# A change to a kernel

A Trainium2 kernel in Tile. Each change is traced through the code before it is run; then its result is given, and at the end why.

## The inputs

From the reference program:

~~~python
D_MODEL = 1024
BATCH = 1
SEQ = 2048
DEPTH = 1
HGRN_KDIM = 128
HGRN_VDIM = 128
HGRN_HEADS = D_MODEL // HGRN_KDIM
HGRN_WIDTH = HGRN_HEADS * HGRN_KDIM
GLA_CHUNK = 64
SG_CHUNK = 128
SG_GROUP_CH = 128
SG_GROUPS = D_MODEL // SG_GROUP_CH
SG_WIDTH = SG_GROUPS * SG_GROUP_CH
IN_SPLITS = (HGRN_WIDTH, HGRN_WIDTH, HGRN_WIDTH, HGRN_WIDTH, HGRN_WIDTH,
             SG_WIDTH, SG_WIDTH, SG_WIDTH, D_MODEL, D_MODEL)
IN_WIDTH = 5 * HGRN_WIDTH + 3 * SG_WIDTH + 2 * D_MODEL
RMS_EPS = 1e-6
LN_EPS = 1e-5
LB_FLOOR = 1e-20
kernel_name = "hgrn2_spatial_gating_hybrid_encoder"
_drawn_inputs = setup_inputs
def setup_inputs(seed: int = 0) -> dict:
    key = jax.random.key(seed)
    ks = jax.random.split(key, 16)
    f32 = jnp.float32
    x = jax.random.normal(ks[0], (BATCH, SEQ, D_MODEL), f32)
    norm_w = 1.0 + 0.05 * jax.random.normal(ks[1], (DEPTH, D_MODEL), f32)
    w_in = jax.random.normal(ks[2], (DEPTH, D_MODEL, IN_WIDTH), f32) * D_MODEL ** -0.5
    lower_bounds = 0.1 * jax.random.normal(ks[3], (DEPTH, 2, HGRN_WIDTH), f32)
    gnorm_w = 1.0 + 0.05 * jax.random.normal(ks[4], (DEPTH, HGRN_VDIM), f32)
    ln_w = 1.0 + 0.05 * jax.random.normal(ks[5], (DEPTH, SG_WIDTH), f32)
    ln_b = 0.02 * jax.random.normal(ks[6], (DEPTH, SG_WIDTH), f32)
    w_s = jax.random.normal(ks[7], (DEPTH, SG_GROUPS, SG_CHUNK, SG_CHUNK), f32) * SG_CHUNK ** -0.5
    b_s = 1.0 + 0.1 * jax.random.normal(ks[8], (DEPTH, SG_GROUPS, SG_CHUNK), f32)
    w_proj_a = jax.random.normal(ks[9], (DEPTH, HGRN_WIDTH, D_MODEL), f32) * HGRN_WIDTH ** -0.5
    w_proj_b = jax.random.normal(ks[10], (DEPTH, SG_WIDTH, D_MODEL), f32) * SG_WIDTH ** -0.5
    w_out = jax.random.normal(ks[11], (DEPTH, D_MODEL, D_MODEL), f32) * D_MODEL ** -0.5
    final_norm_w = 1.0 + 0.05 * jax.random.normal(ks[12], (D_MODEL,), f32)
    return {"x": x, "norm_w": norm_w, "w_in": w_in, "lower_bounds": lower_bounds,
            "gnorm_w": gnorm_w, "ln_w": ln_w, "ln_b": ln_b, "w_s": w_s, "b_s": b_s,
            "w_proj_a": w_proj_a, "w_proj_b": w_proj_b, "w_out": w_out,
            "final_norm_w": final_norm_w}
def setup_inputs(seed=0):
    import zlib
    import numpy as np
    out = dict(_drawn_inputs(seed))
    spreads = {}
    factors = {'gnorm_w': 3.749, 'ln_w': 5.637, 'ln_b': 26.586, 'b_s': 3.136}
    for name, (base, spread) in spreads.items():
        noise = np.random.default_rng([zlib.crc32(name.encode()), seed]).standard_normal(out[name].shape)
        drawn = base * np.exp(spread * noise) if base else spread * noise
        out[name] = __import__('jax').numpy.asarray(drawn.astype(out[name].dtype))
    for name, factor in factors.items():
        out[name] = (out[name] * factor).astype(out[name].dtype)
    return out
~~~

## The kernel

This version passes the check below. Parts that the changes do not touch are left out, as marked.

~~~python
# ... lines 1 to 3 stand in the diff
import concourse.tile as tile
from concourse import mybir
from concourse._compat import with_exitstack
from concourse.masks import make_identity, make_lower_triangular, make_upper_triangular
F32 = mybir.dt.float32
F16 = mybir.dt.float16
BF16 = mybir.dt.bfloat16
I32 = mybir.dt.int32
AF = mybir.ActivationFunctionType
ALU = mybir.AluOpType
AX = mybir.AxisListType
PSUM = bass.MemoryType.PSUM
DRAM = bass.MemoryType.DRAM
P = 128
T = 2048
D = 1024
KT = D // P
H = 8
NT = T // P
NSEG = 4
SEG = 512
U = 256
NP = T // U
RMS_EPS = 1e-6
LN_EPS = 1e-5
LB_FLOOR = 1e-20
C_Q, C_FF, C_FB, C_I, C_GA, C_U, C_V, C_GB, C_MA, C_MB = (1024 * i for i in range(10))
BIG = 2.0 ** 50
F_MIN = 1e-35
# ... lines 33 to 37 left out
class Trunk:
# ... lines 39 to 45 left out
    def consts(self):
        nc, tc, ctx = self.nc, self.tc, self.ctx
        c = self.c = ctx.enter_context(tc.tile_pool(name="consts", bufs=1))
        self.sm = ctx.enter_context(tc.tile_pool(name="small", bufs=4))
        self.dram = ctx.enter_context(tc.tile_pool(name="scratch", bufs=1, space=DRAM))
# ... lines 51 to 59 left out
    def scale_x(self):
# ... lines 61 to 63 left out
        with tc.tile_pool(name="ctmp", bufs=1) as ct:
            nwt = ct.tile([P, KT], F32, name="nwt")
            nc.sync.dma_start(out=nwt, in_=self.nw.rearrange("(p k) -> p k", k=KT))
# ... lines 67 to 79 left out
    def decays(self):
# ... lines 81 to 83 left out
        self.lnw, self.lnb = (c.tile([P, KT], F32, name=n) for n in ("lnw", "lnb"))
        nc.sync.dma_start(out=self.lnw, in_=self.ln_w)
        nc.sync.dma_start(out=self.lnb, in_=self.ln_b)
        with tc.tile_pool(name="ctmp", bufs=1) as ct:
            lbt = ct.tile([P, 2, H], F32, name="lbt")
            nc.sync.dma_start(out=lbt, in_=self.lower_bounds)
            e = ct.tile([P, 2, H], F32, name="lbe")
            nc.vector.tensor_tensor(out=e, in0=lbt, in1=lbt, op=ALU.subtract)
            nc.scalar.activation(out=e, in_=e, func=AF.Exp)
            r = ct.tile([P, 2, H], F32, name="lbr")
            nc.vector.reciprocal(out=r, in_=e)
            nc.vector.tensor_tensor(out=e, in0=e, in1=r, op=ALU.mult)
            nc.vector.tensor_tensor(out=e, in0=e, in1=e, op=ALU.subtract)
            self.fa = c.tile([P, 2, H], F32, name="fa")
            nc.vector.tensor_scalar(out=self.fa, in0=e, scalar1=LB_FLOOR, scalar2=None, op0=ALU.max)
            self.fb = c.tile([P, 2, H], F32, name="fb")
            nc.vector.tensor_scalar(out=self.fb, in0=e, scalar1=-1.0, scalar2=1.0, op0=ALU.mult, op1=ALU.add)
            self.fbs = c.tile([P, 2, H], F32, name="fbs")
            nc.vector.tensor_scalar(out=self.fbs, in0=self.fb, scalar1=1.0 / BIG, scalar2=None, op0=ALU.mult)
    def pow2(self, s, inv, ss, room=0):
        nc = self.nc
        t = self.sm.tile([P, 1], F32, name="p2t")
        nc.vector.tensor_scalar(out=t, in0=ss, scalar1=1e-36, scalar2=None, op0=ALU.max)
        nc.vector.tensor_scalar(out=t.bitcast(I32), in0=t.bitcast(I32), scalar1=0x7F000000, scalar2=1,
                                op0=ALU.bitwise_and, op1=ALU.logical_shift_right)
        nc.vector.tensor_scalar(out=inv, in0=t, scalar1=2.0 ** (64 - 15 + room), scalar2=None,
                                op0=ALU.mult)
        nc.vector.reciprocal(out=s, in_=inv)
    def plan(self):
        w, U4 = self.w_in, range(4)
        todo = []
        for hp in U4:
            todo += [(w, c + U * hp) for c in (C_I, C_Q, C_FF, C_FB)]
        todo += [(w, C_V, 2), (w, C_V + 2 * U, 2)]
# ... lines 118 to 124 stand in the diff
    def step(self, most=2):
        if self.made and callable(self.made[-1][1]):
            self.made[-1] = self.made[-1][0], self.made[-1][1]()
        if self.todo and len(self.made) < most:
            self.made.append((self.todo[0], self.load(*self.todo.pop(0))))
    def load(self, w, c0, width=1):
        halves = self.halves(w, c0, width)
        for _ in range(width):
            next(halves)
        return lambda: next(halves)
    def halves(self, w, c0, width):
        nc, sm = self.nc, self.sm
        K, N = KT // width, width * U
        got = []
        for i in range(width):
            raw = self.wu.tile([P, K, N], F32, name="wraw", tag="wsplit")
            wt = None if got else self.wu.tile([P, 2, K, N], F16, name="wsplit")
            nc.sync.dma_start(out=raw, in_=w[i * K * P:(i + 1) * K * P, c0:c0 + N].rearrange("(k p) n -> p k n", p=P))
            ss = sm.tile([P, 2], F32, name="wss")
            junk = wt[:, 1] if wt is not None else got[0][1][:, 0]
            for h in range(2):
                ks = slice(h * K // 2, (h + 1) * K // 2)
                nc.scalar.activation(out=junk[:, ks], in_=raw[:, ks], func=AF.Square, accum_out=ss[:, h:h + 1])
            sb = sm.tile([P, 2], BF16, name="wsb")
            nc.gpsimd.tensor_copy(out=sb, in_=ss)
            got.append((raw, wt, sb))
            yield
        pb = self.pg.tile([P, 1], F32, name="misc")
        for i, (_, _, sb) in enumerate(got):
            for h in range(2):
                nc.tensor.matmul(pb, self.ones16, sb[:, h:h + 1], start=not (i or h), stop=(i == width - 1 and h == 1))
        s = sm.tile([P, 1], F32, name="ws")
        inv = sm.tile([P, 1], F32, name="winv")
        self.pow2(s, inv, pb)
        us = sm.tile([P, 1], F32, name="wus", bufs=12)
        nc.vector.tensor_tensor(out=us, in0=inv, in1=self.isx, op=ALU.mult)
        out = []
        for raw, wt, _ in got:
            if wt is None:
                wt = self.wu.tile([P, 2, K, N], F16, name="wsplit")
            for h in range(2):
                ks = slice(h * K // 2, (h + 1) * K // 2)
                nc.scalar.activation(out=wt[:, 0, ks], in_=raw[:, ks], func=AF.Copy, scale=s)
            nc.vector.scalar_tensor_tensor(out=wt[:, 1].rearrange("p k n -> p (k n)"),
                                           in0=raw.rearrange("p k n -> p (k n)"), scalar=s,
                                           in1=wt[:, 0].rearrange("p k n -> p (k n)"),
                                           op0=ALU.mult, op1=ALU.subtract)
            out.append(wt)
        yield (out if width > 1 else out[0]), us
    def mm3(self, ps, lh, ll, rh, rl):
        nc = self.nc
        for k in range(KT):
# ... lines 177 to 194 stand in the diff
        xt = self.xT[b]
        self.mm3(ps, lambda k: wt[:, 0, k, cs], lambda k: wt[:, 1, k, cs],
                 lambda k: xt[:, 0, k, :], lambda k: xt[:, 1, k, :])
    def proj_tm(self, ps, wt, pr):
        for j in range(2):
            t = 2 * pr + j
            xt, ts = self.xT[t // 4], slice((t % 4) * P, (t % 4) * P + P)
            self.mm3(ps[:, j, :], lambda k: xt[:, 0, k, ts], lambda k: xt[:, 1, k, ts],
                     lambda k: wt[:, 0, k, :], lambda k: wt[:, 1, k, :])
    def proj_wide(self, ps, ws, xt, ts):
        self.mm3(ps, lambda k: xt[:, 0, k, ts], lambda k: xt[:, 1, k, ts],
                 lambda k: ws[2 * k // KT][:, 0, k % (KT // 2), :], lambda k: ws[2 * k // KT][:, 1, k % (KT // 2), :])
    def x_load(self, t):
        xt = self.xp.tile([P, D], F32, name="xt")
        self.nc.sync.dma_start(out=xt, in_=self.x[t * P:(t + 1) * P, :])
        return xt
    def x_tile(self, b, j, nwb, xt):
        nc, sm = self.nc, self.sm
        dst, ts = self.xT[b], slice(j * P, j * P + P)
        ss = sm.tile([P, 1], F32, name="xss", tag="ss")
        nc.scalar.activation(out=dst[:, 1, :, ts], in_=xt.rearrange("p (k t) -> p k t", t=P), func=AF.Square,
                             accum_out=ss)
        rstd = self.rstd(ss, D)
        for i in range(2):
            ks, xh = slice(4 * i, 4 * i + 4), xt[:, i * SEG:(i + 1) * SEG]
            nc.vector.scalar_tensor_tensor(out=xh, in0=xh, scalar=rstd, in1=nwb[i], op0=ALU.mult, op1=ALU.mult)
            pt = self.pk.tile([P, 4, P], F32, name="xps", tag=("sc", "pk", "pu", "po")[(2 * j + i) % 4],
                              bufs=2 if (2 * j + i) % 4 == 0 else 1)
            for k in range(4):
                nc.tensor.transpose(pt[:, k, :], xh[:, k * P:(k + 1) * P], self.ident)
            nc.scalar.activation(out=dst[:, 0, ks, ts], in_=pt, func=AF.Copy, scale=self.sx)
# ... lines 226 to 237 left out
    def phase1(self):
        nc, tc = self.nc, self.tc
        with ExitStack() as es:
            E = es.enter_context
# ... lines 242 to 244 left out
            self.gof = E(tc.tile_pool(name="g_of", bufs=5, **R))
# ... lines 246 to 248 left out
            self.pk = E(tc.tile_pool(name="p_k", bufs=1, space=PSUM))
            self.xT = [self.xTp.tile([P, 2, KT, SEG], F16, name="xT", tag="xT") for b in range(NSEG)]
            qs, vt, nwb = [None] * NSEG, [None] * NSEG, []
            with tc.tile_pool(name="xp", bufs=3) as self.xp:
                first = [self.x_load(0)]
                self.scale_x()
                with tc.high_priority(40):
                    wi = self.load(*self.todo[0])
                for i in range(2):
                    t = self.gat.tile([P, SEG], F32, name="nwb", tag="at")
                    nc.sync.dma_start(out=t, in_=self.nw[i * SEG:(i + 1) * SEG].partition_broadcast(P))
                    nwb.append(t)
                for b in range(NSEG):
                    for j in range(4):
                        self.x_tile(b, j, nwb, first.pop() if first else self.x_load(4 * b + j))
                        if j == 1 and b == 0:
                            with tc.high_priority(40):
                                self.made.append((self.todo.pop(0), wi()))
                                wi = self.unit(self.w_in, C_I, ahead=0)
                                vt[0] = self.v_seg(0, *wi, range(1))
                        elif j % 2:
                            vt[b] = self.v_seg(b, *wi, range(j // 2, j // 2 + 1), vt[b])
                    if b == 0:
                        wq = self.unit(self.w_in, C_Q, ahead=0)
                    qs[b] = self.q_seg(0, 0, b, *wq)
            self.gs = E(tc.tile_pool(name="g_s", bufs=10))
            self.decays()
            self.wd1, self.df, self.mask = [], [], []
            for d in range(2):
                w1 = c1.tile([P, SEG], F32, name=f"wd1_{d}")
                nc.gpsimd.memset(w1, 0.0)
                nc.gpsimd.memset(w1[:, (63 if d == 0 else 0)::64], BIG)
                self.wd1.append(w1)
                f1 = c1.tile([P, SEG], F32, name=f"df_{d}")
                nc.gpsimd.memset(f1, 0.0)
                self.df.append(f1)
# ... lines 285 to 300 stand in the diff
                    of[s] = scores[0], self.gof.tile([P, 4, P], F32, name="of")
                begin = state if s != (0 if d == 0 else NSEG - 1) else None
                def go():
                    nonlocal state
# ... lines 305 to 311 stand in the diff
                        nc.sync.dma_start(out=self.o_d[4 * s:4 * s + 4, h].rearrange("c p v -> p c v"), in_=o)
                outs = out
            wfb = [None, None]
            for hp in range(H // 2):
                if hp:
                    wi = self.unit(self.w_in, C_I + U * hp)
                    vt = list(vt)
                    for b in range(NSEG - 1, -1, -1):
# ... lines 320 to 326 stand in the diff
                    h = 2 * hp + hh
                    for d in range(2):
                        for s in (range(NSEG) if d == 0 else range(NSEG - 1, -1, -1)):
                            if h and d == 0:
                                qs[s] = self.q_seg(h, hh, s, *wq)
                            if not hh and s == (NSEG - 1 if d else 0):
                                wfb[d] = self.unit(self.w_in, (C_FB if d else C_FF) + U * hp)
                            ops = self.gla_operands(h, hh, d, s, *wfb[d], qs[s])
                            if late:
                                finish(late)
                            late = h, hh, d, s, ops, vt[s]
                            if h == H - 1 and d and s >= NSEG - 2:
                                self.step(1)
            self.v_order = [4 * b + n for b in (1, 3, 0, 2) for n in range(4)]
            self.wv = self.unit(self.w_in, C_V, ahead=0)
            self.first = []
            for t in range(2):
                self.first.append(self.pin.tile([P, SEG], F32, name="pin"))
                b, n = self.v_order[t] // 4, self.v_order[t] % 4
                self.proj_wide(self.first[t], self.wv[0], self.xT[b], slice(n * P, n * P + P))
                if t == 0:
                    finish(late)
            flush()
    def v_seg(self, b, wt, us, js=range(2), v=None):
        v = self.gv.tile([P, 4, U], F32, name="vt") if v is None else v
        for j in js:
            ps = self.pin.tile([P, 2, U], F32, name="pin")
            self.proj_tm(ps, wt, 2 * b + j)
            self.nc.scalar.activation(out=v[:, 2 * j:2 * j + 2, :], in_=ps, func=AF.Copy, scale=us)
        return v
    def q_seg(self, h, hh, s, wt, us):
        nc = self.nc
        ps = self.pin.tile([P, SEG], F32, name="pin")
        self.proj_ch(ps, wt, hh * P, s)
        sg = self.gt.tile([P, SEG], F32, name="qsig", tag="kk")
        nc.scalar.activation(out=sg, in_=ps, func=AF.Sigmoid, scale=us)
# ... lines 363 to 366 left out
        nc.scalar.activation(out=sg, in_=q, func=AF.Square, accum_out=self.qss[:, h * NSEG + s:h * NSEG + s + 1])
        return q
    def gla_operands(self, h, hh, d, s, wt, us, q):
        nc, gt = self.nc, self.gt
        fa, fb, fbs = (z[:, d, h:h + 1] for z in (self.fa, self.fb, self.fbs))
        ps = self.pin.tile([P, SEG], F32, name="pin")
# ... lines 373 to 376 left out
        nc.scalar.activation(out=fz[:, 1:SEG + 1], in_=ps, func=AF.Sigmoid, scale=us)
        kk = gt.tile([P, SEG], F32, name="kk")
        nc.scalar.activation(out=kk, in_=ps, func=AF.Sigmoid, scale=nus)
# ... lines 380 to 407 left out
        first, last = (0, 1) if d == 0 else (1, 0)
        kt = gt.tile([P, 2, 6, 64], F32, name="kt")
        kh, wh = (z.rearrange("p (m n b c) -> p m n b c", m=2, b=2, c=64) for z in (kk, w))
        for dst, b in ((kt[:, :, 0:2], first), (kt[:, :, 2 + last::2], last)):
            nc.vector.tensor_tensor(out=dst, in0=kh[:, :, :, b], in1=wh[:, :, :, b], op=ALU.mult)
        fe2 = fe.rearrange("p (n b) -> p n b", b=2)
        nc.vector.tensor_tensor(out=kt[:, :, 2 + first::2], in0=kt[:, :, 0:2],
                                in1=fe2[:, :, last:last + 1].rearrange("p (m n) b -> p m n b", m=2)
# ... lines 416 to 418 left out
        nc.vector.tensor_tensor(out=e8[:, :, last], in0=fe2[:, :, 0], in1=fe2[:, :, 1], op=ALU.mult)
# ... lines 420 to 425 left out
    def gla_scores(self, d, kt, ff, at):
        nc, gt = self.nc, self.gt
        first, last = (0, 1) if d == 0 else (1, 0)
# ... lines 429 to 432 left out
        lr = slice(64 * last, 64 * last + 64)
# ... lines 434 to 443 left out
        def masked(out, src, z):
            nc.vector.tensor_tensor(out=out, in0=src, in1=m[z, z].unsqueeze(1).to_broadcast([64, src.shape[1], 64]),
# ... lines 446 to 452 left out
            at = self.gat.tile([P, 4, P], F32, name="at")
# ... lines 454 to 467 left out
    def gla_states(self, hh, d, ks, e8, v, st):
        nc = self.nc
        last = 1 - d
# ... lines 471 to 475 left out
        states = []
        for n in order:
            sn = self.gs.tile([P, P], F32, name="st")
            with self.tc.high_priority(URGENT):
                if st is None:
                    nc.vector.tensor_copy(out=sn, in_=pu[:, n, :])
                else:
                    nc.vector.scalar_tensor_tensor(out=sn, in0=st, scalar=e8[:, n, last:last + 1],
                                                   in1=pu[:, n, :], op0=ALU.mult, op1=ALU.add)
            st = sn
            states.append(sn)
        return states
    def gla_outputs(self, hh, d, at, o_st, q0, v, states):
        nc, sm = self.nc, self.sm
        po = self.pk.tile([P, 4, P], F32, name="po")
        hs = slice(hh * P, hh * P + P)
        order = range(4) if d == 0 else range(3, -1, -1)
        for n, st in zip(order, states):
            if d:
                nc.tensor.matmul(po[:, n, :], at[:, n, :], v[:, n, hs], start=True, stop=(st is None))
            if st is not None:
                nc.tensor.matmul(po[:, n, :], q0[:, n * P:(n + 1) * P], st, start=(d == 0), stop=True)
        begin = states[0] is None
        if d == 0:
            if begin:
                nc.gpsimd.memset(o_st[:, 0, :], 0.0)
            return nc.scalar.activation(out=o_st[:, int(begin):, :], in_=po[:, int(begin):, :], func=AF.Copy)
        o = self.gof.tile([P, 4, P], F32, name="ob", bufs=2)
        nc.vector.tensor_tensor(out=o, in0=po, in1=o_st, op=ALU.add)
# ... lines 505 to 553 left out
    class Make:
        def __init__(self, tr, src, rt, scale, kind):
            self.tr, self.nc, self.src, self.rt, self.kind = tr, tr.nc, src, rt, kind
            self.s, self.inv = scale or (None, None)
        def load(self):
            self.raw, self.tmp = self.rt.tile([P, 2, 1024], F32, name="raw"), None
            self.flat = self.raw.rearrange("p h n -> p (h n)")
            self.src(self.raw)
# ... lines 562 to 574 left out
        def scale(self):
            self.s, self.inv = self.tr.scale([self.sb[:, i:i + 1] for i in range(2)], ("ws7", "winv7"), 12)
        def sums(self, i):
# ... lines 578 to 581 left out
            t2, t3, t4 = (self.tmp[:, j] if len(b11.shape) == 2 else
# ... lines 583 to 603 left out
    def split(self, out, src, s):
        nc = self.nc
        nc.scalar.activation(out=out[0], in_=src, func=AF.Copy, scale=s)
        nc.vector.scalar_tensor_tensor(out=out[1], in0=src, scalar=s, in1=out[0], op0=ALU.mult, op1=ALU.subtract)
    def scale(self, sums, names, bufs):
        nc, sm = self.nc, self.sm
# ... lines 610 to 618 left out
    def make_w(self, w, c0, u, rt, scale=None):
        wide = scale is not None
# ... lines 621 to 628 left out
        return self.Make(self, src, rt, scale, "wide" if wide else "unit")
# ... lines 630 to 634 left out
    def seven(self, side, mm, su, take):
# ... lines 636 to 638 left out
        def copy(ps):
            t = self.zs.tile([P, SEG], F32, name="zs")
            self.nc.scalar.activation(out=t, in_=ps, func=AF.Copy, scale=su)
# ... lines 642 to 666 left out
    def mm12(self, ps, lhs, rhs, start):
        nc = self.nc
        for k in range(4):
            for n, (x, y) in enumerate(((0, 0), (0, 1), (1, 0))):
                nc.tensor.matmul(ps, lhs(x, k), rhs(y, k), start=start and not (k or n),
                                 stop=k == 3 and n == 2, skip_group_check=True)
    def side_by_side(self, gens, slots):
        for n in range(7):
            for g in gens:
                next(g)
            for f in slots.get(n, ()):
                f()
    def value(self, ps, su, more):
        if more is not None:
            self.nc.vector.scalar_tensor_tensor(out=more, in0=ps, scalar=su, in1=more, op0=ALU.mult, op1=ALU.add)
        return more
    def func(self, out, ps, su, more, func):
        if more is None:
            self.nc.scalar.activation(out=out, in_=ps, func=func, scale=su)
        else:
            self.nc.scalar.activation(out=out, in_=more, func=func)
    def x_group(self, side, p, unit, take):
        t, su = unit
        def mm(ps, n, start):
            x, y = PRODUCTS[n]
            self.mm12(ps, lambda i, k: self.wblock(t, i, y, k), lambda i, k: self.xa(p, x, i, k), start)
        return self.seven(side, mm, su, take)
    def values(self):
# ... lines 695 to 712 stand in the diff
            mv = sm.tile([P, 2], F32, name="bmv")
            nc.vector.bn_aggr(out=mv, in_=st[t])
            r = sm.tile([P, 1], F32, name="lrs")
            nc.gpsimd.tensor_scalar(out=r, in0=mv[:, 1:2], scalar1=LN_EPS, scalar2=1.0, op0=ALU.add, op1=ALU.mult)
            nc.gpsimd.tensor_tensor(out=r, in0=r, in1=self.mhalf, op=ALU.pow)
            nc.vector.tensor_scalar(out=V[t], in0=V[t], scalar1=mv[:, 0:1], scalar2=r,
                                    op0=ALU.subtract, op1=ALU.mult)
            nc.sync.dma_start(out=self.v_d[order[t] // 4][:, :, order[t] % 4, :], in_=V[t])
        early = 3
        ps = {}
        for u in range(2):
            for t in range(early):
# ... lines 725 to 733 stand in the diff
        right = dict(side="right", reuse_waits="tile")
        xs = self.ctx.enter_context(tc.tile_pool(name="xs", bufs=4, **right))
        self.xsp = xs
        self.xs = [[xs.tile([P, 2, 3, 2, SEG], F16, name="xs") for _ in range(2)] for _ in range(2)]
        self.rt = self.ctx.enter_context(tc.tile_pool(name="rt", bufs=1, **right))
        self.w7 = self.ctx.enter_context(tc.tile_pool(name="w7", bufs=2, **right)), "w7"
        self.own = [self.make_w(*x) for x in self.x_units()]
        first, second = self.own[0:2]
        for t in range(early, NT):
            parts = ([self.x_parts((t - 3) // 4, (t - 3) % 4)] if 3 <= t < 11 else []) + \
                    ([self.x_last((t - 8) // 4, (t - 8) % 4)] if 8 <= t else [])
            for u in range(2):
                norm(t, u, product(t, u))
                for x in parts:
                    next(x)
            if t == 11:
                first.load()
            elif t == 12:
                first.square()
            elif t == 13:
                first.scale()
                first.sums(0)
                first.sums(1)
            elif t == 14:
                for i in range(4):
                    first.split(i, self.w7)
        second.load()
        second.square()
        second.scale()
# ... lines 763 to 779 left out
    def own_slots(self, r):
# ... lines 781 to 784 left out
        return {0: [lambda: half(0)], 1: [lambda: half(1), b.load], 3: [b.square], 4: [b.scale],
                5: [lambda: b.sums(0)], 6: [lambda: b.sums(1)]}
    def branch_b(self):
        nc, tc, sm = self.nc, self.tc, self.sm
        with ExitStack() as es:
            left = lambda name, bufs: es.enter_context(tc.tile_pool(name=name, bufs=bufs, reuse_waits="tile"))
            c3 = left("b_sg", 1)
            wsT = c3.tile([P, KT, P], F32, name="wsT")
            nc.sync.dma_start(out=wsT, in_=self.wsT_d)
            bsb = c3.tile([P, KT, P], F32, name="bsb")
# ... lines 795 to 802 left out
            for u in range(4):
# ... lines 804 to 816 left out
                def values(p):
                    unit = self.unit7(2 * u)
                    def take(i, j, ps, more):
                        v = self.value(ps, unit[1], more)
                        t = self.zs.tile([P, SEG], F32, name="zs") if v is None else v
                        self.func(t, ps, unit[1], v, AF.Gelu_apprx_tanh)
# ... lines 823 to 834 left out
                todo = list(order)
                if u == 0:
                    slots.setdefault(0, []).append(lambda: self.mixing_bias(0, wsT, bsb))
                    slots.setdefault(6, []).append(lambda: self.mixing_bias(1, wsT, bsb))
                for n in (1, 1, 2, 2, 3, 3, 4, 5):
                    slots.setdefault(n, []).append(lambda: mix(*todo.pop(0)))
                self.side_by_side([values(p) for p in range(2)], slots)
                assert not todo
                slots = self.own_slots(2 * u + 1)
                for n in range(4):
                    slots.setdefault(n + 2, []).append(lambda at=4 * u + n: weigh(at))
# ... lines 846 to 859 left out
        at = 4 * u + 2 * j + i
        nc.scalar.activation(out=junk, in_=y, func=AF.Square, accum_out=self.yss[kind][p][:, at:at + 1])
    def z_scale(self, kind, p):
        nc, sm = self.nc, self.sm
# ... lines 864 to 867 left out
        self.zscale[kind, p] = self.scale([sb], ("zs7", "zinv7"), 8)
    def make_z(self, kind, p, k, rt):
        src = lambda raw: self.nc.sync.dma_start(out=raw, in_=self.y_d[kind][p][k].rearrange("p h i t -> p h (i t)"))
        return self.Make(self, src, rt, self.zscale.get((kind, p)), "z")
    def merge_gates(self):
# ... lines 873 to 875 left out
        with ExitStack() as es:
# ... lines 877 to 880 left out
            made = {}
            def out_scale():
# ... lines 883 to 886 left out
                self.out_scale = self.scale([sb], ("wos", "woinv"), 1)
            def begin(e):
# ... lines 889 to 897 left out
                m.load()
                made[e] = m
            def weigh(e):
                m = made[e]
                if m.inv is None:
                    m.square()
                    m.scale()
                m.sums(0)
                m.sums(1)
            def end(e, i):
                m = made[e]
# ... lines 909 to 915 left out
            for v in range(8):
                mat, u = v // 4, v % 4
                slots = self.own_slots(8 + v)
                add = lambda n, f: slots.setdefault(n, []).append(f)
# ... lines 920 to 940 left out
    def branch_a(self):
# ... lines 942 to 947 left out
        def pre(m):
            return {2: [m.load], 4: [m.square], 5: [m.scale], 6: [lambda: m.sums(0), lambda: m.sums(1)]}
# ... lines 950 to 994 left out
    def load_z(self, key, k):
        d, _ = self.kept[key, k]
# ... lines 997 to 1009 left out
    def final(self, z, last):
# ... lines 1011 to 1013 left out
        for n in range(6):
# ... lines 1015 to 1027 left out
            for u in range(4):
                slots = {}
                if n == 0 and u == 0:
                    slots = last()
                    slots[0].insert(0, self.late_turn)
                if mk:
# ... lines 1034 to 1042 left out
                    if u < 3:
                        slots[at + 1].append(mk[u + 1].load)
                if u == 3 and n < 4:
                    early = self.make_z(*((1, 0), (1, 1), (2, 0), (2, 1))[n], 0, self.rt)
                    slots.setdefault(4, []).append(early.load)
# ... lines 1048 to 1060 left out
    def branch(self, side, kind, p, u, z, w):
# ... lines 1062 to 1064 left out
        def load(d, i, j):
            got = self.zs.tile([P, SEG], F32, name="zs")
            nc.sync.dma_start(out=got, in_=d[p][u][:, j, i])
            return got
        def take(i, j, ps, more):
            m = load(self.sg_d[kind], i, j)
            o = load(self.mb_d, i, j) if kind else None
# ... lines 1072 to 1085 left out
    def output(self, side, p, t, z, W):
        nc, sm = self.nc, self.sm
        su = self.unscale(self.zscale[2, p][1], W[0][1])
        row = lambda i: slice(SEG * (2 * p + i) + P * t, SEG * (2 * p + i) + P * (t + 1))
        cols = lambda j: slice(SEG * j, SEG * (j + 1))
        xo, sq = {}, sm.tile([P, 4], F32, name="osq", bufs=2)
        def take(i, j, ps, more):
            x = xo[i, j] = self.zs.tile([P, SEG], F32, name="zs")
            nc.sync.dma_start(out=x, in_=self.x[row(i), cols(j)])
# ... lines 1095 to 1105 left out
            r = self.rstd(s[:, 0:1], D)
            for h in range(2):
                nc.vector.scalar_tensor_tensor(out=xo[i, h], in0=xo[i, h], scalar=r, in1=self.fnw_t[:, cols(h)],
                                               op0=ALU.mult, op1=ALU.mult)
                nc.sync.dma_start(out=self.out[row(i), cols(h)], in_=xo[i, h])
        def mm(ps, n, start):
            x, y = PRODUCTS[n]
            self.mm12(ps, lambda i, k: z[k][:, i, SEG * x + P * t:SEG * x + P * (t + 1)],
                      lambda i, k: W[k][0][:, i, SEG * y:SEG * (y + 1)], start)
        return self.seven(side, mm, su, take)
    def range_flag(self):
        nc, tc, sm = self.nc, self.tc, self.sm
        if True:
            fm = sm.tile([P, 1], F32, name="fmin")
            nc.vector.tensor_reduce(out=fm, in_=self.fend.rearrange("p d h s -> p (d h s)"), op=ALU.min, axis=AX.X)
            qm = sm.tile([P, 1], F32, name="qmax")
            nc.vector.tensor_reduce(out=qm, in_=self.qss, op=ALU.max, axis=AX.X)
            nc.vector.tensor_scalar(out=fm, in0=fm, scalar1=F_MIN, scalar2=None, op0=ALU.is_ge)
            nc.vector.tensor_scalar(out=qm, in0=qm, scalar1=Q_MAX, scalar2=None, op0=ALU.is_le)
            nc.vector.tensor_tensor(out=fm, in0=fm, in1=qm, op=ALU.mult)
            pc = self.pg.tile([1, 1], F32, name="cnt", tag="misc")
            nc.tensor.matmul(pc, fm, self.ones[:, 0:1], start=True, stop=True)
            fl = sm.tile([1, 1], I32, name="flag", bufs=1)
            nc.vector.tensor_scalar(out=fl, in0=pc, scalar1=float(P) - 0.5, scalar2=None, op0=ALU.is_lt)
        return nc.values_load(fl[0:1, 0:1], min_val=0, max_val=1)
    def exact(self):
        nc, tc, sm = self.nc, self.tc, self.sm
        cols = [self.dram.tile([P, H, T], F32, name=f"x_{n}") for n in ("q", "ff", "kf", "fb", "kb")]
        v_d = self.dram.tile([NT, P, D], F32, name="x_v")
        with ExitStack() as es:
            E = es.enter_context
            t = E(tc.tile_pool(name="x_t", bufs=2))
            pin = self.pin
            own = self.wu, self.sm
            self.sm = sm = E(tc.tile_pool(name="x_sm", bufs=4))
            self.wu = E(tc.tile_pool(name="x_wu", bufs=3))
            for hp in range(H // 2):
                wi, ui = self.load(self.w_in, C_I + U * hp)()
                for pr in range(NP):
                    ps = pin.tile([P, 2, U], F32, name="pin")
                    self.proj_tm(ps, wi, pr)
                    v = t.tile([P, 2, U], F32, name="v")
                    nc.scalar.activation(out=v, in_=ps, func=AF.Copy, scale=ui)
                    nc.sync.dma_start(out=v_d[2 * pr:2 * pr + 2, :, U * hp:U * (hp + 1)]
                                      .rearrange("c p n -> p c n"), in_=v)
                for d, base in enumerate((C_FF, C_FB, C_Q)):
                    wt, us = self.load(self.w_in, base + U * hp)()
                    neg = sm.tile([P, 1], F32, name="xneg")
                    nc.vector.tensor_scalar(out=neg, in0=us, scalar1=-1.0 if d < 2 else float(P) ** -0.5,
                                            scalar2=None, op0=ALU.mult)
                    for hh in range(2):
                        h = 2 * hp + hh
                        for s in range(NSEG):
                            ss = slice(s * SEG, (s + 1) * SEG)
                            ps = pin.tile([P, SEG], F32, name="pin")
                            self.proj_ch(ps, wt, hh * P, s)
                            a = t.tile([P, SEG], F32, name="a")
                            nc.scalar.activation(out=a, in_=ps, func=AF.Sigmoid, scale=us)
                            if d == 2:
                                nc.vector.scalar_tensor_tensor(out=a, in0=ps, scalar=neg, in1=a,
                                                               op0=ALU.mult, op1=ALU.mult)
                                nc.sync.dma_start(out=cols[0][:, h, ss], in_=a)
                                continue
                            nc.vector.tensor_scalar(out=a, in0=a, scalar1=self.fb[:, d, h:h + 1],
                                                    scalar2=self.fa[:, d, h:h + 1], op0=ALU.mult, op1=ALU.add)
                            nc.sync.dma_start(out=cols[1 + 2 * d][:, h, ss], in_=a)
                            k = t.tile([P, SEG], F32, name="k")
                            nc.scalar.activation(out=k, in_=ps, func=AF.Sigmoid, scale=neg)
                            nc.vector.tensor_scalar(out=k, in0=k, scalar1=self.fb[:, d, h:h + 1], scalar2=None,
                                                    op0=ALU.mult)
                            nc.sync.dma_start(out=cols[2 + 2 * d][:, h, ss], in_=k)
        self.wu, self.sm = own
        with ExitStack() as es:
            E = es.enter_context
            st = E(tc.tile_pool(name="x_s", bufs=1))
            t = E(tc.tile_pool(name="x_b", bufs=2))
            S = st.tile([P, H, P], F32, name="S")
            for d in range(2):
                nc.vector.memset(S, 0.0)
                with tc.For_i(0, NT, 1) as it:
                    c = it if d == 0 else NT - 1 - it
                    blk = []
                    for i in (0, 1 + 2 * d, 2 + 2 * d):
                        b = t.tile([P, H, P], F32, name=f"b{i}", tag=f"b{min(i, 1 + (i + 1) % 2)}", bufs=1)
                        nc.sync.dma_start(out=b, in_=cols[i].rearrange("p h (c t) -> p c h t", t=P)
                                          [:, bass.ds(c, 1)].rearrange("p c h t -> p (c h) t"))
                        blk.append(b)
                    q, f, k = blk
                    for n in range(P):
                        n = n if d == 0 else P - 1 - n
                        vb = t.tile([P, H, P], F32, name="vb", bufs=4)
                        nc.sync.dma_start(out=vb, in_=v_d[bass.ds(c, 1), n].rearrange("c n -> (c n)")
                                          .partition_broadcast(P))
                        nc.vector.tensor_tensor(out=vb, in0=vb, in1=k[:, :, n:n + 1].to_broadcast([P, H, P]),
                                                op=ALU.mult)
                        nc.vector.tensor_tensor(out=S, in0=S, in1=f[:, :, n:n + 1].to_broadcast([P, H, P]),
                                                op=ALU.mult)
                        nc.vector.tensor_tensor(out=S, in0=S, in1=vb, op=ALU.add)
                        row = t.tile([1, H, P], F32, name="row")
                        o_row = self.o_d[bass.ds(c, 1), :, n, :]
                        for g in range(2):
                            po = self.pin.tile([1, 4, P], F32, name="po", tag="pin")
                            for i in range(4):
                                h = 4 * g + i
                                nc.tensor.matmul(po[:, i, :], q[:, h, n:n + 1], S[:, h, :], start=True, stop=True)
                            nc.scalar.activation(out=row[:, 4 * g:4 * g + 4, :], in_=po, func=AF.Copy)
                        if d == 1:
                            old = t.tile([1, H, P], F32, name="old")
                            nc.sync.dma_start(out=old, in_=o_row)
                            nc.vector.tensor_tensor(out=row, in0=row, in1=old, op=ALU.add)
                            nc.vector.tensor_tensor(out=old, in0=row, in1=row, op=ALU.mult)
                            r = t.tile([1, H], F32, name="r")
                            nc.vector.tensor_reduce(out=r, in_=old, op=ALU.add, axis=AX.X)
                            nc.gpsimd.tensor_scalar(out=r, in0=r, scalar1=1.0 / P, scalar2=RMS_EPS,
                                                    op0=ALU.mult, op1=ALU.add)
                            nc.gpsimd.tensor_tensor(out=r, in0=r, in1=self.mhalf[0:1, :].to_broadcast([1, H]),
                                                    op=ALU.pow)
                            nc.vector.tensor_tensor(out=row, in0=row, in1=r.unsqueeze(2).to_broadcast([1, H, P]),
                                                    op=ALU.mult)
                        nc.sync.dma_start(out=o_row, in_=row)
    def run(self):
        nc, tc, ctx = self.nc, self.tc, self.ctx
        self.consts()
        self.fend = self.c.tile([P, 2, H, T // 64], F32, name="fend")
        self.qss = self.c.tile([P, H * NSEG], F32, name="qss")
        self.yss = [[self.c.tile([P, 16], F32, name=f"yss_{i}_{p}") for p in range(2)] for i in range(3)]
        self.wss = self.c.tile([P, 16], F32, name="wss_out")
        self.o_d = self.dram.tile([NT, H, P, P], F32, name="o_d")
        self.v_d = [self.dram.tile([P, KT, 4, P], F32, name=f"v_{b}") for b in range(NSEG)]
        def blocks(name):
            return [[self.dram.tile([P, 2, 2, SEG], F32, name=f"{name}_{p}_{k}") for k in range(4)] for p in range(2)]
        self.y_d = [blocks(name) for name in ("yb", "ya", "mg")]
        self.sg_d = [blocks(name) for name in ("gb", "ga")]
        self.mb_d = blocks("mb")
        self.kept, self.zscale, self.rot = {}, {}, [(0, 1, 2), (0, 1, 2)]
        self.xTp = ctx.enter_context(tc.tile_pool(name="xTp", bufs=NSEG))
        self.pq = None
        with tc.tile_pool(name="p_misc", bufs=1, space=PSUM, reuse_waits="tile") as self.pg, \
                tc.tile_pool(name="p_in", bufs=2, space=PSUM) as self.pin, tc.tile_pool(name="wu", bufs=5) as self.wu:
            self.phase1()
            with tc.tile_pool(name="p_v", bufs=5, space=PSUM, reuse_waits="tile") as self.pin, \
                    tc.tile_pool(name="vw", bufs=3, reuse_waits="tile") as self.vw:
                self.values()
        self.pq = ctx.enter_context(tc.tile_pool(name="p_q", bufs=1, space=PSUM, reuse_waits="tile"))
        self.branch_b()
        self.merge_gates()
        self.z_from = iter(([(self.xTp, "xT")] * 2 + [(self.xsp, "xs")] * 2) * 6)
        z, last = self.branch_a()
        fnw = ctx.enter_context(tc.tile_pool(name="e_c", bufs=1, reuse_waits="tile"))
        self.fnw_t = fnw.tile([P, D], F32, name="fnw")
        nc.sync.dma_start(out=self.fnw_t, in_=self.fnw.partition_broadcast(P))
        self.final(z, last)
@with_exitstack
def encoder(ctx, tc, *args):
    Trunk(ctx, tc, *args).run()
_OUT = (T, D)
def kernel(**inputs):
    import numpy as np
    import concourse.bacc as bacc
    from concourse.bass_utils import run_bass_kernel_spmd
    g = {k: np.asarray(v) for k, v in inputs.items()}
    lay = [
        ("x", g["x"].reshape(T, D)),
        ("norm_w", g["norm_w"].reshape(D)),
        ("w_in", g["w_in"][0]),
        ("lower_bounds", g["lower_bounds"].reshape(2, H, P).transpose(2, 0, 1)),
        ("gnorm_w", g["gnorm_w"].reshape(P, 1)),
        ("ln_w", g["ln_w"].reshape(KT, P).T),
        ("ln_b", g["ln_b"].reshape(KT, P).T),
        ("w_s", g["w_s"][0].transpose(2, 0, 1)),
        ("b_s", g["b_s"][0]),
# ... lines 1277 to 1283 left out
    for name, a in lay:
        a = np.ascontiguousarray(a)
        arrays[f"in_{name}_dram"] = a
        args.append(nc.dram_tensor(f"in_{name}_dram", a.shape, mybir.dt.from_np(a.dtype), kind="ExternalInput").ap())
    args.append(nc.dram_tensor("out_0_dram", _OUT, F32, kind="ExternalOutput").ap())
# ... lines 1289 to 1292 left out
~~~

## The check

Each version is built for the chip and then run in the instruction-level simulator with its race detector on. The run must end, and the outputs must be finite and agree with the reference within bounds. A version can fail by a data race, a semaphore race, a deadlock, NaN or inf, wrong values, a read of memory that it has not written, or a refusal by the build. The simulator fills memory that was never written with NaN and refuses most reads of bytes that still belong to an earlier tile. Tile gives a tile its slot at its first write; tiles of one tag take their slots in the order in which the code first writes them, while other ready work may be reordered; a deadlock over slots is found when the kernel is built. The race detector takes semaphore waits and drains, with what follows from them, as order. Queue order serves between TensorE's matmuls and transposes, except in the row-tile case below; on another engine it does not order a compute instruction's write after an earlier compute instruction's read, whatever the distance. It also counts as data races, when nothing orders them, two engines on one PSUM bank and 32-partition quadrant, reads included; two matmuls from different row tiles of one tiling mode into one bank and quadrant; and two Pool instructions in which different Q7 cores both read or both write the same 16 partitions, the cores being counted from each operand's start partition. A wait on an engine's compute instruction covers its earlier compute instructions. Most reads of SBUF or PSUM bytes last written under another tensor's name are refused, padding included.

## Change 1, to the kernel above

~~~diff
--- before.py
+++ after.py
@@ -1,3 +1,4 @@
+import math
 from contextlib import ExitStack
 from functools import partial
 import concourse.bass as bass
@@ -118,7 +119,7 @@
         self.todo, self.made, self.hooks = todo, [], []
     def unit(self, w, c0, ahead=2):
         while self.todo and len(self.made) < 1 + ahead and not (self.made and len(self.todo[0]) > 2):
-            self.made.append((self.todo[0], self.hook(4, self.load(*self.todo.pop(0)))))
+            self.made.append((self.todo[0], self.hook(15 * SEG, self.load(*self.todo.pop(0)))))
         what, got = self.made.pop(0)
         assert what[0] is w and what[1] == c0
         return got() if callable(got) else got
@@ -177,18 +178,19 @@
             nc.tensor.matmul(ps, lh(k), rh(k), start=(k == 0), stop=False)
             nc.tensor.matmul(ps, lh(k), rl(k), start=False, stop=False)
             nc.tensor.matmul(ps, ll(k), rh(k), start=False, stop=(k == KT - 1))
-            self.run_hooks(k)
-    def run_hooks(self, k=KT):
-        todo, self.hooks = [f for n, f in self.hooks if n <= k], [h for h in self.hooks if h[0] > k]
+            self.run_hooks(3 * math.prod(ps.shape[1:]))
+    def run_hooks(self, cols):
+        self.hooks = [(n - cols, f) for n, f in self.hooks]
+        todo, self.hooks = [f for n, f in self.hooks if n <= 0], [h for h in self.hooks if h[0] > 0]
         for f in todo:
             f()
-    def hook(self, k, f):
+    def hook(self, cols, f):
         got = []
         def once():
             if not got:
                 got.append(f())
             return got[0]
-        self.hooks.append((k, once))
+        self.hooks.append((cols, once))
         return once
     def proj_ch(self, ps, wt, col, b):
         cs = slice(col, col + P)
@@ -285,16 +287,17 @@
                 m = c1.tile([P, P], F32, name=f"mask_{d}")
                 (make_upper_triangular if d == 0 else make_lower_triangular)(nc, m, 1.0, True)
                 self.mask.append(m)
-            state, of, late, outs = None, [None] * NSEG, None, None
+            state, last, of, late, outs = None, None, [None] * NSEG, None, None
             def flush():
                 nonlocal outs
                 if outs:
                     outs()
                 outs = None
-            def finish(seg):
-                nonlocal state, outs
+            def finish(seg, cols=6 * SEG):
+                nonlocal last, outs
                 h, hh, d, s, ops, v = seg
-                self.run_hooks(2)
+                if last:
+                    last()
                 scores = self.gla_scores(d, *ops[:2], of[s][0] if d else None)
                 flush()
                 if d == 0:
@@ -305,7 +308,7 @@
                     states = self.gla_states(hh, d, scores[1], ops[3], v, begin)
                     state = states[-1]
                     return states
-                states = self.hook(1, go)
+                last = states = self.hook(cols, go)
                 def out(at_o=of[s]):
                     o = self.gla_outputs(hh, d, *at_o, ops[2], v, [begin] + states()[:-1])
                     if d:
@@ -320,7 +323,7 @@
                         vt[b] = self.v_seg(b, *wi)
                         flush()
                         if late:
-                            finish(late)
+                            finish(late, 24 * SEG)
                             late = None
                     wq = self.unit(self.w_in, C_Q + U * hp)
                 for hh in range(2):
@@ -695,18 +698,22 @@
         nc, tc, sm = self.nc, self.tc, self.sm
         wv = [self.wv, self.unit(self.w_in, C_V + SEG, ahead=0)]
         V, st, order = {}, {}, self.v_order
+        vus = [sm.tile([P, 1], F32, name="vus", bufs=2) for _ in range(2)]
         def product(t, u):
             if u == 0 and t < len(self.first):
                 return self.first[t]
             ps = self.pin.tile([P, SEG], F32, name="pin")
             self.proj_wide(ps, wv[u][0], self.xT[order[t] // 4], slice(order[t] % 4 * P, order[t] % 4 * P + P))
             return ps
+        def unscales():
+            for u in range(2):
+                nc.vector.tensor_copy(out=vus[u], in_=wv[u][1])
         def norm(t, u, ps):
             if u == 0:
                 V[t] = self.vw.tile([P, KT, P], F32, name="V")
                 st[t] = sm.tile([P, 2, 6], F32, name="bst")
             v = V[t][:, 4 * u:4 * u + 4].rearrange("p g c -> p (g c)")
-            nc.scalar.activation(out=v, in_=ps, func=AF.Gelu_apprx_tanh, scale=wv[u][1])
+            nc.scalar.activation(out=v, in_=ps, func=AF.Gelu_apprx_tanh, scale=vus[u] if st.get("late") else wv[u][1])
             nc.vector.bn_stats(out=st[t][:, u], in_=v)
             if u == 0:
                 return
@@ -725,9 +732,12 @@
                 ps[t, u] = product(t, u)
                 if u == 0 and t < len(self.first):
                     norm(t, u, ps[t, u])
+        unscales()
         flag = self.range_flag()
         with tc.If(flag > 0):
             self.exact()
+            unscales()
+        st["late"] = True
         for t in range(early):
             for u in range(int(t < len(self.first)), 2):
                 norm(t, u, ps[t, u])
~~~

### Trace

1. The hunks, in order.
- `import math`: no buffer.
- `unit`: the hook threshold for a weight load's second half goes from `4` (a k index) to `15 * SEG` = 7680 columns. It touches `wu` tag "wsplit" (bufs=5), `pg` tag "misc" and `sm` tag "wus" (bufs=12).
- `mm3`, `run_hooks`, `hook`: each k step subtracts `3 * prod(ps.shape[1:])` from every pending hook.
- `finish`: `self.run_hooks(2)` becomes `last()`; new parameter `cols=6 * SEG`.
- `last = states = self.hook(cols, go)`: moves the emission of `gla_states` (pool `gs`, PSUM tag "pu").
- `finish(late, 24 * SEG)` at a change of `hp`.
- `values`: two [P,1] F32 tiles of tag "vus", bufs=2; `unscales` copies `wv[u][1]` into them; `norm` takes them as `scale` once `st["late"]` is set.
- `unscales()` before `range_flag`, and again inside `tc.If` after `exact`.

2. Hook arithmetic. `proj_ch` and `proj_wide` use [P,512]: 1536 per k, 12288 per call. `proj_tm` uses `ps[:, j, :]` of 256 columns: 768 per k, 6144 per call of `mm3`. On a 512-wide product 3072 fires after k=1 and 7680 after k=4, the old points. On `proj_tm`, 7680 needs 10 steps and fires at k=1 of the second `mm3`. The value 12288 needs 16 steps, one whole `v_seg` pair. Can a hook firing inside `run_hooks` corrupt the list? `self.hooks` is reassigned before any `f()` runs, and `once` returns `got[0]` on a repeat call.

3. Is `state` current when `begin = state` is read? `last()` at the top of `finish` runs the previous `go`, which sets `state = states[-1]`. First call: `last` is None and s=0, d=0 gives `begin` None. Middle call (h=0, d=0, s=2): the `go` of s=1 has fired in the `gla_operands` projection, so `last()` returns the cached list. Final call: `flush()` calls `states()`, which forces `go`. The dropped `run_hooks(2)` fired only hooks with n <= 2, the state hook, so no weight hook loses a trigger. A weight hook still pending is forced by `got() if callable(got)`.

4. The change of `hp`, for hp=1. `unit(C_I + 256)` pops `wi` and hooks the load of `C_FF + 256` at 7680.
- b=3: `v_seg` writes the new `vt[3]`; the weight hook fires after 10 of its 32 steps. `flush()` emits the outputs of (d=1, s=1). `finish(late, 12288)` emits scores for (d=1, s=0) and hooks `go`.
- b=2: `go` fires at the end of pair j=0, before that pair's activation into `v[:, 0:2, :]`. It reads the old `vt[0]`, held in `seg`. `flush()` after b=2 emits the outputs.
Does the new `vt[2]` need the slot of old `vt[0]`? Old tiles were first written as 0..3 for hp=0; `vt[1]`, `vt[2]`, `vt[3]` have their last readers emitted by the `flush()` after b=3, and the outputs of (d=1, s=0) were already emitted after all of b=2 in the passing order. `go` moves by 15 k-steps only and still precedes `gla_outputs`, its only other consumer besides the next `go`. The bufs of `gv` and `gt` are left out. Tiles `ks` and `e8` live half a `v_seg` longer, and `v_seg` allocates only from `gv` and `pin`, so no new claim on them appears in that window.

5. Slots of "wsplit". The tiles are created in the same code order within each load of width 1: raw, then `wt`, whose `junk` is written at load time. Only the release of `raw` comes later. Before `unit(C_Q)` loads the next unit, 128 steps of `v_seg` have passed, so the hook has fired. Live at most: `wi`, `wq`, `wf` raw and `wt`, four of five.
In the steady loop, `unit(C_FB)` precedes `gla_operands`, whose projection fires the hook at k=4 as before. In phase 1, `unit(..., ahead=0)` for `C_Q` may create a hook and force it at once through `got()`; the leftover entry later returns the cache.

6. Accumulation groups. A hook emits `matmul(pb, ..., start=True)` in the middle of a `pin` group. The Trainium skill, PSUM — Partial Sum Buffer, says a first matmul clears the written-bits over its own bank only. `pb` is in `pg` and `pu` in `pk`, live tiles apart from the `pin` tile, so the open group keeps its bits. Inside the tile [P,2,256], group j=0 stops before j=1 starts; that order is unchanged.

7. Who writes `vus` before it is read? `nc.vector.tensor_copy(out=vus[u], in_=wv[u][1])` runs for u=0,1 before the `If`, on every path. That is two tiles in two slots, first written in code order, outside the branch. The early `norm` calls for t=0,1, u=0 see `st.get("late")` as None and read `wv[0][1]`. The key "late" does not clash with the integer keys. Operands are F32 SBUF to SBUF on VectorE, and the activation's `scale` is a [P,1] pointer of the same shape and dtype as `us`. Both are legal.

8. Are the `us` tiles still valid at both copies? `wv[0][1]` and `wv[1][1]` belong to `self.sm`, tag "wus", 12 slots. `exact` swaps `self.sm` to `x_sm` for its 16 loads and restores it, so those loads take no slot from the outer tag. No other "wus" tile is printed between the creation of `wv[1]` and the `If`. The `sm` captured in `values` is the outer pool. The last read of `us` is now the copy inside the branch.

9. The second write of `vus`, inside the branch. It follows the first write on VectorE; Tile tracks write-after-write on the tile and generates the wait. No read of `vus` lies between the two copies. ScalarE reads it after the branch, and Tile schedules an `If` body as one unit that outside instructions do not interleave with. The data dependency on both writes is tracked; how the skipped branch settles its semaphore counts is inside the builder, and the Trainium skill does not say. Taken or skipped, the value equals `wv[u][1]`. The hooks also run in `exact`'s projections: `wv[1]` was forced by `unit`, so at most a cached entry remains and nothing is emitted inside the branch. After 3 early `proj_wide` calls or more (36864 columns) the list is empty.

10. VectorE neighbours. The first copies precede `tensor_reduce` on `fend`, a different tile; those in the branch follow the `For_i` loops. Each copy has one SBUF input from partition 0, so neither can be the instruction whose two inputs start in different quadrants in that hang. Space grows by two small slots.

11. Weighing. The hooks fire at the old points on 512-wide products and later on `proj_tm`, with every consumer forcing its producer through `once`. No printed line gives a slot cycle, a stale read or a changed value. The riskiest new access is ScalarE's read of `vus[u]` after a conditional rewrite; the unconditional `unscales()` ahead of `flag = self.range_flag()` closes it. A slot deadlock from the later `go` ranks next and remains only possible. The forecast is a pass.

Verdict before the run: it passes the check (chance of passing: 80 in 100).

### Result

The version deadlocked.

~~~text
DeadlockException: Deadlock detected!
Tile pin_10359 (needed by I-10320, BassTileConditionalBlock from kernel.py::737) is waiting for a slot of tag 'pin' (without tag= or offset=, a tile's tag is its name) of pool 'p_v' (bufs=5); only 4 of that tag's slots are held (by pin_10193, pin_10218, pin_10243, pin_10268), but this control-flow block can't start until as many are free as its body uses.
If the tiles on a line above must be live at the same time, raise bufs= for their tag or give some of them another tag.
  line 1299, in kernel: with tile.TileContext(nc) as tc:
~~~

## Trying a fix

The block needs slots of `pin` in `p_v`, which has 5. Four are held, and one free is fewer than its body uses. With `early = 3` there are six products; two sit in `self.first`, so (0,1), (1,1), (2,0) and (2,1) hold the four. Their `norm` calls stand after the `If`. Before the change they read only `wv[u][1]` and the product, so they could run ahead of the block and free the slots. Now their activation reads `vus[u]`, which the added `unscales()` after `self.exact()` writes inside the block. The norms wait for the block and the block waits for their slots. A repair must leave `vus` no writer in the branch. The copy before `range_flag` already holds the same value, while more `bufs` would cost PSUM banks.

~~~diff
--- before.py
+++ after.py
@@ -737,5 +737,4 @@
         with tc.If(flag > 0):
             self.exact()
-            unscales()
         st["late"] = True
         for t in range(early):
~~~

The late norms then depend only on the unconditional copies, so they can run before the block and give back all four `pin` slots, as in the passing version. No value changes, since `exact` leaves `wv[u][1]` alone, and no space is added. `V` has three slots for the three early tiles. The remaining risk is a fault in the moved hooks that this deadlock hid; the schedule already reached the block past phase 1, so that risk is small. Chance of passing: 90 in 100.

The patched version passed the check.

The patched version passed in the simulator, not on a chip. The patch cures the cycle and gives up the second copy in the branch, which rewrote the same value. The moved hooks were never run alone. "A repair must leave `vus` no writer in the branch" is too strong: `exact` could instead draw on `p_in`, at `pin = self.pin` and at `po`. That the late `norm` calls ran ahead of the block is inferred.

## Why change 1 failed

The message gives the rule: a control-flow block cannot start until as many slots are free as its body uses. The body draws on the pool of the waiting products through `pin = self.pin` in `exact`. That line and the four held tiles also stand in the passing kernel. What protected it was that the late `norm` calls read nothing from the branch, so Tile could move them ahead of it (inferred).

On a chip. The build stops while the instructions are being ordered, so no program exists and nothing reaches a chip.

The trace in hindsight. Step 9 stood on the deciding edge: "ScalarE reads it after the branch ... The data dependency on both writes is tracked". It treated that dependency as safety and never asked what the delayed `norm` calls hold while they wait. Step 8 checked that `exact` swaps `self.sm` but not which PSUM pool it draws on. No step counted `p_v`.

Step 11's "No printed line gives a slot cycle" is false for the same reason. Its argument from the unconditional `unscales()` rules out an unwritten read only. Its second suspect, a deadlock from the later `go`, is no fault: the patched version keeps those lines and passes.

One count: in step 4 `go` moves by 14 k-steps (from the 2nd to the 16th), not 15. Step 3's "Final call: `flush()` calls `states()`, which forces `go`" is false: after `finish(late)` at t=0 the `proj_wide` of t=1 fires the hook at k=1, so `flush()` only gets the cached list. Neither slip bears on the deadlock.

To carry over. When a change makes instructions after a `tc.If` depend on its body, for example by reading a tile written inside it, list the tiles that only those instructions release, and compare the slots left free with the pools and tags from which the branch body allocates.
